# A change to a kernel

A Trainium2 kernel in Tile for eight cores. Each change is traced through the code before it is run; then its result is given, and at the end why.

## The inputs

From the reference program:

~~~python
D_MODEL = 1024
BATCH = 1
SEQ = 512
DEPTH = 2
GRID_W = 64
MEM_LEN = 256
EPS = 1e-6
NA_HEADS = 8
NA_HEAD_DIM = 64
NA_WIN_H_MAX = 8
NA_WIN_W = 16
NA_WIDTH = NA_HEADS * NA_HEAD_DIM
MLA_HEADS = 8
MLA_Q_RANK = 384
MLA_KV_RANK = 256
MLA_NOPE = 64
MLA_ROPE = 32
MLA_V = 64
MLA_QK = MLA_NOPE + MLA_ROPE
MLA_WIDTH = MLA_HEADS * MLA_V
MLA_Q_BLOCK = 128
ROPE_BASE = 10000.0
ROPE_AXIS_FREQS = MLA_ROPE // 4
MIX_WIDTH = NA_WIDTH + MLA_WIDTH
IN_COLS = 3 * NA_WIDTH + MLA_Q_RANK + MLA_KV_RANK + MLA_ROPE
MEM_HEADS = 4
MEM_HEAD_DIM = 128
MEM_WIDTH = MEM_HEADS * MEM_HEAD_DIM
D_FF = 2816
CONV_W = 3
kernel_name = "hybrid_natten_mla_memory_convffn_encoder"
_drawn_inputs = setup_float32
def setup_float32(seed: int = 0) -> dict:
    key = jax.random.key(0)
    ks = iter(jax.random.split(key, 32))
    L = DEPTH
    return {
        "x": jax.random.normal(next(ks), (BATCH, SEQ, D_MODEL), jnp.float32),
        "mem": jax.random.normal(next(ks), (BATCH, MEM_LEN, D_MODEL), jnp.float32),
        "mix_norm_g": _g(next(ks), (L, D_MODEL)),
        "w_in": _w(next(ks), (L, D_MODEL, IN_COLS), D_MODEL),
        "na_q_g": _g(next(ks), (L, NA_HEAD_DIM)),
        "na_k_g": _g(next(ks), (L, NA_HEAD_DIM)),
        "na_rpb": 0.02 * jax.random.normal(next(ks), (L, NA_HEADS, 2 * NA_WIN_H_MAX - 1, 2 * NA_WIN_W - 1), jnp.float32),
        "q_lat_g": _g(next(ks), (L, MLA_Q_RANK)),
        "kv_lat_g": _g(next(ks), (L, MLA_KV_RANK)),
        "w_uq": _w(next(ks), (L, MLA_Q_RANK, MLA_HEADS * MLA_QK), MLA_Q_RANK),
        "w_ukv": _w(next(ks), (L, MLA_KV_RANK, MLA_HEADS * (MLA_NOPE + MLA_V)), MLA_KV_RANK),
        "mla_q_g": _g(next(ks), (L, MLA_QK)),
        "mla_k_g": _g(next(ks), (L, MLA_QK)),
        "grp_out_g": _g(next(ks), (L, MIX_WIDTH)),
        "w_out": _w(next(ks), (L, MIX_WIDTH, D_MODEL), MIX_WIDTH),
        "mem_norm_g": _g(next(ks), (L, D_MODEL)),
        "mem_tok_norm_g": _g(next(ks), (L, D_MODEL)),
        "mem_w_q": _w(next(ks), (L, D_MODEL, MEM_WIDTH), D_MODEL),
        "mem_w_kv": _w(next(ks), (L, D_MODEL, 2 * MEM_WIDTH), D_MODEL),
        "mem_q_g": _g(next(ks), (L, MEM_HEAD_DIM)),
        "mem_k_g": _g(next(ks), (L, MEM_HEAD_DIM)),
        "mem_w_o": _w(next(ks), (L, MEM_WIDTH, D_MODEL), MEM_WIDTH),
        "ffn_norm_g": _g(next(ks), (L, D_MODEL)),
        "ffn_w_up": _w(next(ks), (L, D_MODEL, 2 * D_FF), D_MODEL),
        "ffn_conv_w": _w(next(ks), (L, CONV_W, 2 * D_FF), CONV_W),
        "ffn_conv_b": 0.02 * jax.random.normal(next(ks), (L, 2 * D_FF), jnp.float32),
        "ffn_w_down": _w(next(ks), (L, D_FF, D_MODEL), D_FF),
    }
def setup_float32(seed=0):
    import zlib
    import numpy as np
    out = dict(_drawn_inputs(seed))
    spreads = {}
    factors = {'na_q_g': 5.543,
     'na_k_g': 4.835,
     'na_rpb': 5.629,
     'q_lat_g': 5.516,
     'kv_lat_g': 2.904,
     'mla_q_g': 5.724,
     'mla_k_g': 5.662,
     'mem_norm_g': 8.0,
     'mem_tok_norm_g': 8.0,
     'mem_q_g': 8.0,
     'mem_k_g': 8.0,
     'ffn_norm_g': 3.941,
     'ffn_conv_b': 3.518}
    for name, (base, spread) in spreads.items():
        noise = np.random.default_rng([zlib.crc32(name.encode()), seed]).standard_normal(out[name].shape)
        drawn = base * np.exp(spread * noise) if base else spread * noise
        out[name] = __import__('jax').numpy.asarray(drawn.astype(out[name].dtype))
    for name, factor in factors.items():
        out[name] = (out[name] * factor).astype(out[name].dtype)
    return out
def setup_inputs():
    return {k: jnp.asarray(v).astype(jnp.bfloat16) for k, v in setup_float32(0).items()}
~~~

## The kernel

This version passes the check below. Parts that the changes do not touch are left out, as marked.

~~~python
import ml_dtypes
import numpy as np
from concourse import bass, mybir
BF = mybir.dt.bfloat16
F16 = mybir.dt.float16
F32 = mybir.dt.float32
F32R = mybir.dt.float32r
ACTF = mybir.ActivationFunctionType
OP = mybir.AluOpType
AX = mybir.AxisListType
GROUPS = [list(range(8))]
EPS = 1e-6
# ... lines 13 to 16 left out
def _consts():
# ... lines 18 to 22 left out
    cs = np.ones((128, 512), np.float32)
# ... lines 24 to 45 left out
    mats = np.concatenate([ident, anti, ones, blk, o96, dup, swp], 1)
    oh = np.zeros((8, 16, 128), np.float32)
    for c in range(16):
        for r_ in range(8):
            oh[r_, c, c * 8 + r_] = 1
    masks = np.zeros((128, 3, 32, 8), np.float32)
    for qp in range(128):
        cq = 15 - qp // 8
        for var, base in enumerate((16, 0, 48)):
            ca = base + cq
            lo = min(max(ca - 8, 0), 48)
            for ck in range(32):
                ka = base - 8 + ck
                if not (lo <= ka < lo + 16):
                    masks[qp, var, ck] = NEG
    return cs, mats, masks.reshape(128, 768), oh.reshape(8, 2048)
class K:
    pass
def kernel(tc, ins, outs):
    nc = tc.nc
    out = outs[0]
# ... lines 67 to 77 stand in the diff
    tt = nc.vector.tensor_tensor
    stt = nc.vector.scalar_tensor_tensor
    ts = nc.vector.tensor_scalar
    with (
        tc.sbuf_pool(name="cst", bufs=1) as cst,
        tc.sbuf_pool(name="wts", bufs=1) as wts,
        tc.sbuf_pool(name="w16", bufs=3) as w16,
        tc.sbuf_pool(name="w1", bufs=1) as w1,
        tc.sbuf_pool(name="b8", bufs=2) as b8,
        tc.sbuf_pool(name="b4", bufs=2) as b4,
        tc.sbuf_pool(name="t2", bufs=4) as t2,
        tc.sbuf_pool(name="fa", bufs=6) as fa,
        tc.sbuf_pool(name="ha", bufs=6) as ha,
        tc.sbuf_pool(name="sm", bufs=4) as sm,
        tc.sbuf_pool(name="xp", bufs=2) as xp,
        tc.psum_pool(name="ps", bufs=8) as pp,
    ):
        def ps(name):
# ... lines 96 to 122 stand in the diff
        for l in range(2):
            pd = nc.dram_tensor(f"rpbpad{l}", [1, 512], BF)
            gp(out=pd[:], in_=zpad[:])
            gp(out=pd[0:1, PAD:PAD + 465], in_=ins["na_rpb"][l].rearrange("h a b -> h (a b)"))
            tp_ = ha.tile([8, 288], BF, name=f"TP{l}", tag="h")
            gp(out=tp_[:, 0:264], in_=bass.AP(pd, PAD - 8, [[31, 8], [1, 264]]))
# ... lines 129 to 145 stand in the diff
            gp(out=GS[56 + 8 * l:64 + 8 * l, 0:64], in_=ins["grp_out_g"][l, 0:512].rearrange("(k p) -> k p", p=64))
# ... lines 147 to 153 stand in the diff
        m16 = cst.tile([128, 3, 128], F16, name="m16")
        nc.vector.tensor_copy(m16[:], mats[:, 0:3, :])
        ident16, anti16, ones16 = m16[:, 0, :], m16[:, 1, :], m16[:, 2, :]
        mr = cst.tile([128, 3, 128], F32R, name="mr")
        nc.vector.tensor_copy(mr[:], mats[:, 2:5, :])
        onesR, blkR, o96R = mr[:, 0, :], mr[:, 1, :], mr[:, 2, :]
        xps = pp.tile([128, 8, 64], BF, name="xps", tag="ps")
        for k in range(8):
# ... lines 162 to 200 stand in the diff
                bp = pp.tile([128, 8, 32], F32, name="bp", tag="ps")
                for c in range(16):
                    src = TP[l][:, c:c + 248].rearrange("j (r e) -> j r e", e=31)
                    win = bass.AP(src.tensor, src.offset, [src.ap[0], (31, 8), (1, 32)])
                    mm(bp[:], oh[:, c, :], win, start=c == 0, stop=c == 15)
                bm = cst.tile([128, 3, 32, 8], F16, name=f"BM{l}")
                for v in range(3):
                    tt(bm[:, v], bp[:].rearrange("p r c -> p c r"), masks[:, v], OP.add)
                BM.append(bm)
        def load_weights(l):
# ... lines 211 to 254 stand in the diff
            M.tok = b4.tile([128, 2, 1024], BF, name="memtok", tag="b4")
            nc.sync.dma_start(out=M.tok[:], in_=ins["mem"][0].rearrange("(b p) d -> p b d", p=128))
            M.w = wts.tile([128, 8, 2, 128], BF, name="memw", tag="wmo")
            src = ins["mem_w_kv"].rearrange("l (k p) (h n) -> l p k h n", p=128, h=2)
            for h in range(2):
                nc.sync.dma_start(
                    out=M.w[:, :, h, :],
                    in_=src[bass.ds(pid // 4, 1), :, :, h, bass.ds((pid % 4) * 128, 128)].rearrange("l p k n -> (l p) k n"))
        epsc = cst.tile([128, 1], F32, name="epsc")
        nc.vector.memset(epsc[:], EPS)
        def nparts(o):
            return 0
        def rstd(o, i):
            n = o.shape[0]
            base = nparts(o)
            act(o, i, ACTF.Ln, bias=epsc[base:base + n, :])
            act(o, o, ACTF.Exp, scale=-0.5)
        def hilo(dst_hi, dst_lo, src):
            act(dst_hi, src, ACTF.Copy)
            if dst_lo is not None:
                tt(dst_lo, src, dst_hi, OP.subtract)
        def xnorm(xT, grow, lo, nm):
            sq = fa.tile([128, 8, 64], F32R, name="sq" + nm, tag="f")
            act(sq[:], xT[:], ACTF.Square, scale=1.0 / 32.0)
            st = ps("st" + nm)
            for k in range(8):
                mm(st[:, 0:64], onesR, sq[:, k, :], start=k == 0, stop=k == 7)
# ... lines 282 to 288 stand in the diff
                tt(hi[:], xg[:], rb, OP.mult)
                return [hi]
            tt(xg[:], xg[:], rb, OP.mult)
            lot = ha.tile([128, 8, 64], F16, name="lo" + nm, tag="h")
            hilo(hi[:], lot[:], xg[:])
            return [hi, lot]
        def mem_kv():
            mT = b8.tile([128, 8, 256], F32, name="mT", tag="b8")
            for kk in range(2):
# ... lines 298 to 304 stand in the diff
            st = ps("mst")
            for k in range(8):
                mm(st[:, 0:256], onesR, sq[:, k, :], start=k == 0, stop=k == 7)
            r = fa.tile([128, 256], F32, name="mr_", tag="f")
            rstd(r[:], st[:, 0:256])
            tt(mT[:], mT[:], GB[:, 48:56].unsqueeze(2).to_broadcast([128, 8, 256]), OP.mult)
            tt(mT[:], mT[:], r[:].unsqueeze(1).to_broadcast([128, 8, 256]), OP.mult)
            hi = b4.tile([128, 8, 256], F16, name="mhi", tag="b4")
            lo = b4.tile([128, 8, 256], F16, name="mlo", tag="b4")
            hilo(hi[:], lo[:], mT[:])
            snd = t2.tile([128, 768], F16, name="msnd", tag="t2")
            kp = ps("mkp")
            for k in range(8):
                for i, h in enumerate((hi, lo)):
                    mm(kp[:, 0:256], M.w[:, k, 0, :], h[:, k, :], start=k == 0 and i == 0, stop=k == 7 and i == 1)
            sk = fa.tile([128, 256], F32R, name="msk", tag="f")
            act(sk[:], kp[:, 0:256], ACTF.Square, scale=128 ** -0.5)
            st2 = ps("mst2")
            mm(st2[:, 0:256], onesR, sk[:], start=True, stop=True)
            rk = fa.tile([128, 256], F32, name="mrk", tag="f")
            rstd(rk[:], st2[:, 0:256])
            kf = fa.tile([128, 256], F32, name="mkf", tag="f")
            tt(kf[:], kp[:, 0:256], rk[:], OP.mult)
            hilo(snd[:, 0:256], snd[:, 256:512], kf[:])
            vp = ps("mvp")
            for b in range(2):
                for k in range(8):
                    for i, h in enumerate((hi, lo)):
                        mm(vp[:, b * 128:(b + 1) * 128], h[:, k, b * 128:(b + 1) * 128], M.w[:, k, 1, :], start=k == 0 and i == 0, stop=k == 7 and i == 1)
            nc.vector.tensor_copy(snd[:, 512:768], vp[:, 0:256])
            M.kv = w1.tile([128, 8, 768], F16, name="memkv")
            bcast([(M.kv[:], snd[:], dict(repeat="R p f -> S p R f"))])
        def bcast(items):
            with tc.collective(replica_groups=GROUPS, shared_outs=[o for o, _, _ in items], sems=len(items)) as cc:
                incs = [cc.remote_dma_broadcast_einops(o, i, remote_sem=s, **kw) for (o, i, kw), s in zip(items, cc.sems)]
                for (o, _, _), n, s in zip(items, incs, cc.sems):
                    cc.wait_inc(s, n, acquire=[o])
        def residual(xT, p, nm):
            xn = xp.tile([128, 8, 64], F32, name="xT" + nm, tag="xT")
            tt(xn[:], xT[:], p[:].rearrange("p (k t) -> p k t", k=8), OP.add)
            return xn
        def layer(l, xT, W):
            HL = l == 0
            npart = 2 if HL else 1
# ... lines 349 to 360 left out
            for k in range(8):
                for hh in h:
                    mm(krp[64:128, 0:64], W.lat[:, k, 640:704], hh[:, k, :], start=n == 0, stop=n == 8 * npart - 1)
                    n += 1
            lsq = fa.tile([128, 5, 64], F32R, name="lsq", tag="f")
            act(lsq[:, 0:3, :], lps[:, 0:192].rearrange("p (m t) -> p m t", m=3), ACTF.Square, scale=384 ** -0.5)
            act(lsq[:, 3:5, :], lps[:, 192:320].rearrange("p (m t) -> p m t", m=2), ACTF.Square, scale=1.0 / 16.0)
            lst = ps("lst")
            for mchunk in range(3):
                mm(lst[:, 0:64], onesR, lsq[:, mchunk, :], start=mchunk == 0, stop=mchunk == 2)
            for mchunk in range(3, 5):
                mm(lst[:, 64:128], onesR, lsq[:, mchunk, :], start=mchunk == 3, stop=mchunk == 4)
            lr = sm.tile([128, 2, 64], F32, name="lr", tag="s")
            rstd(lr[:], lst[:, 0:128].rearrange("p (a t) -> p a t", a=2))
            lat32 = fa.tile([128, 5, 64], F32, name="lat32", tag="f")
            for mchunk in range(5):
                gcol = 72 + 3 * l + mchunk if mchunk < 3 else 78 + 2 * l + mchunk - 3
                stt(lat32[:, mchunk, :], lps[:, mchunk * 64:(mchunk + 1) * 64], GA[:, gcol:gcol + 1], lr[:, 0 if mchunk < 3 else 1, :], OP.mult, OP.mult)
            lat = [ha.tile([128, 5, 64], F16, name="lath", tag="h")]
# ... lines 380 to 392 stand in the diff
            zst = ps("zst")
# ... lines 394 to 407 stand in the diff
                for k in range(8):
                    for hh in h:
                        mm(vps[64 * g:64 * g + 64, 0:256], hh[:, k, :], W.v[:, k, g * 256:(g + 1) * 256], start=n == 0, stop=n == 8 * npart - 1)
                        n += 1
            sv = w1.tile([64, 2, 8, npart, 64], F16, name="sv" + t, tag="sv")
            def vout(p, which):
                for g in range(2):
                    src = p[64 * g:64 * g + 64, 0:256].rearrange("p (h d) -> p h d", h=4)
                    act(sv[:, which, 4 * g:4 * g + 4, 0, :], src, ACTF.Copy)
                    if HL:
                        tt(sv[:, which, 4 * g:4 * g + 4, 1, :], src, sv[:, which, 4 * g:4 * g + 4, 0, :], OP.subtract)
            vout(vps, 0)
            qp = ps("qp")
            for hd in range(8):
# ... lines 422 to 428 stand in the diff
                n = 0
                for k in range(2):
                    for la in lat:
                        mm(kp[0:64, hd * 64:(hd + 1) * 64], W.ukv[:, k, hd, 0:64], la[:, 3 + k, :], start=n == 0, stop=n == 2 * npart - 1)
                        n += 1
            vlp = ps("vlp")
            for g in range(2):
                n = 0
                for k in range(2):
                    for la in lat:
                        mm(vlp[64 * g:64 * g + 64, 0:256], la[:, 3 + k, :], W.ukv[:, k, 4 * g:4 * g + 4, 64:128], start=n == 0, stop=n == 2 * npart - 1)
                        n += 1
            vout(vlp, 1)
            qsq = fa.tile([128, 512], F32R, name="qsq", tag="f")
            act(qsq[:], qp[:], ACTF.Square, scale=96 ** -0.5)
            ksq = fa.tile([128, 8, 64], F32R, name="ksq", tag="f")
            act(ksq[0:64], kp[0:64, :].rearrange("p (h t) -> p h t", h=8), ACTF.Square, scale=96 ** -0.5)
            act(ksq[64:128], krp[64:128, 0:64].unsqueeze(1).to_broadcast([64, 8, 64]), ACTF.Square, scale=96 ** -0.5)
            qst = ps("qst")
            mm(qst[:], o96R, qsq[:], start=True, stop=True)
# ... lines 449 to 458 left out
            sml = b4.tile([128, 8, 2 * npart, 64], F16, name="sml" + t, tag="b4")
            q32 = fa.tile([128, 8, 64], F32, name="q32", tag="f")
            tt(q32[:], qp[:].rearrange("p (h t) -> p h t", h=8), Tq[l][:].unsqueeze(1).to_broadcast([128, 8, 64]), OP.mult)
            k32 = fa.tile([128, 8, 64], F32, name="k32", tag="f")
            kd = k32 if HL else None
            kq_ = k32[:] if HL else sml[:, :, 1, :]
            tt(kq_[0:64], kp[0:64, :].rearrange("p (h t) -> p h t", h=8), kr[0:64], OP.mult)
            tt(kq_[64:128], krr[64:128, 0:64].unsqueeze(1).to_broadcast([64, 8, 64]), kr[64:128], OP.mult)
            if HL:
                tt(q32[:], q32[:], qr[:].rearrange("p (h t) -> p h t", h=8), OP.mult)
                hilo(sml[:, :, 0, :], sml[:, :, 1, :], q32[:])
                hilo(sml[:, :, 2, :], sml[:, :, 3, :], k32[:])
            else:
                tt(sml[:, :, 0, :], q32[:], qr[:].rearrange("p (h t) -> p h t", h=8), OP.mult)
            rml = b4.tile([128, 2 * npart, 8, 64], F16, name="rml" + t, tag="b4")
            vna = w1.tile([64, npart, 8, 128], F16, name="vna" + t, tag="vna")
            nc.gpsimd.memset(vna[:, 0, :, 64:128], 1.0)
            vml = w1.tile([128, npart, 4, 128], F16, name="vml" + t, tag="vml")
            nc.gpsimd.memset(vml[:, 0, :, 0:64], 1.0)
# ... lines 478 to 492 stand in the diff
                nk = (s1 - s0 + 1) * 64
                var, off = ((1, 8) if b == 0 else (2, 0) if b == 3 else (0, 0))
                sp = ps("sna_")
                pairs = [(0, 0), (1, 0), (0, 1)] if HL else [(0, 0)]
                mm(sp[:, 0:nk], anti16, BM[l][:, var, off:off + nk // 8, :], start=True, stop=False)
                for i, (qa, ka) in enumerate(pairs):
                    mm(sp[:, 0:nk], qna[:, qa, 2 * b:2 * b + 2, :].rearrange("p r t -> p (r t)"), kna[:, ka, s0:s1 + 1, :], start=False, stop=i == len(pairs) - 1)
                nm_ = sm.tile([128, 1], F32, name="nmx", tag="s")
                nc.vector.tensor_reduce(nm_[:], sp[:, 0:nk], AX.X, OP.max, negate=True)
                P = ha.tile([128, 256], F16, name="Pna", tag="h")
                act(P[:, 0:nk], sp[:, 0:nk], ACTF.Exp, bias=nm_[:])
                tp = pp.tile([64, 4, 128], F16, name="tna", tag="ps")
                for j in range(nk // 64):
                    nc.tensor.transpose(tp[:, j, :], P[:, j * 64:(j + 1) * 64], ident16)
                PT = ha.tile([64, 4, 128], F16, name="PTna", tag="h")
                nc.vector.tensor_copy(PT[:, 0:nk // 64, :], tp[:, 0:nk // 64, :])
                n = 0
                for a in range(npart):
                    for j in range(nk // 64):
                        mm(ona[:, b * 128:(b + 1) * 128], vna[:, a, s0 + j, :], PT[:, j, :], start=n == 0, stop=n == npart * (nk // 64) - 1)
# ... lines 513 to 519 left out
            for b in range(4):
                sp = ps("sml_")
                pairs = [(0, 2), (1, 2), (0, 3)] if HL else [(0, 1)]
                for i, (qa, ka) in enumerate(pairs):
                    mm(sp[:], rml[:, qa, 2 * b:2 * b + 2, :].rearrange("p r t -> p (r t)"), rm(ka), start=i == 0, stop=i == len(pairs) - 1)
                nm_ = sm.tile([128, 1], F32, name="nmx", tag="s")
                nc.vector.tensor_reduce(nm_[:], sp[:], AX.X, OP.max, negate=True)
                P = ha.tile([128, 512], F16, name="Pml", tag="h")
                act(P[:], sp[:], ACTF.Exp, bias=nm_[:])
                tp = pp.tile([128, 4, 128], F16, name="tml", tag="ps")
                for j in range(4):
                    nc.tensor.transpose(tp[:, j, :], P[:].rearrange("p (k j) -> p j k", j=4)[:, j, :], ident16)
                PT = ha.tile([128, 4, 128], F16, name="PTml", tag="h")
                act(PT[:], tp[:], ACTF.Copy)
                n = 0
                for a in range(npart):
                    for j in range(4):
                        mm(oml[:, b * 128:(b + 1) * 128], vml[:, a, j, :], PT[:, j, :], start=n == 0, stop=n == npart * 4 - 1)
                        n += 1
            rs2 = fa.tile([128, 512], F32, name="rs2", tag="f")
            nc.vector.reciprocal(rs2[64:128, :], oml[0:64, :])
# ... lines 541 to 546 stand in the diff
            for k in range(8):
                mm(ost[:, 0:64], blkR, osq[:, k, :], start=k == 0, stop=k == 7)
            orr = sm.tile([128, 64], F32, name="orr", tag="s")
            rstd(orr[:], ost[:, 0:64])
            og = fa.tile([128, 8, 64], F32, name="og", tag="f")
            tt(og[:], ro[:], GB[:, 56 + 8 * l:64 + 8 * l].unsqueeze(2).to_broadcast([128, 8, 64]), OP.mult)
            oh = [ha.tile([128, 8, 64], F16, name="oh", tag="h")]
            ob = orr[:].unsqueeze(1).to_broadcast([128, 8, 64])
            if HL:
                oh.append(ha.tile([128, 8, 64], F16, name="ol", tag="h"))
                tt(og[:], og[:], ob, OP.mult)
                hilo(oh[0][:], oh[1][:], og[:])
            else:
                tt(oh[0][:], og[:], ob, OP.mult)
            def proj(w, nk, rhs, nm):
                p = ps(nm)
                for mchunk in range(8):
                    n = 0
                    for k in range(nk):
                        for hh in rhs:
# ... lines 567 to 569 left out
            xT = residual(xT, proj(W.out, 8, oh, "yo"), "b" + t)
# ... lines 571 to 584 left out
            mq = [ha.tile([128, 256], F16, name="mqh", tag="h")]
            if HL:
                mq32 = fa.tile([128, 256], F32, name="mq32", tag="f")
                mq.append(ha.tile([128, 256], F16, name="mql", tag="h"))
# ... lines 589 to 593 left out
            for hp in range(2):
                for e in range(2):
                    hd = 2 * hp + e
# ... lines 597 to 612 left out
            mo = ps("mo")
# ... lines 614 to 623 left out
            xT = residual(xT, proj(W.mo, 4, [om], "ymo"), "c" + t)
# ... lines 625 to 628 left out
            for m in range(3):
                mp = 128 if m < 2 else 96
                conv = []
                for half in range(2):
                    up = ps("up")
# ... lines 634 to 647 left out
                    stt(c3[0:mp, :], ub[0:mp, 16:528], cw[:, 2:3], c2[0:mp, :], OP.mult, OP.add)
                    conv.append(c3)
                th = fa.tile([128, 512], F32, name="th", tag="f")
                act(th[0:mp, :], conv[0][0:mp, :], ACTF.Exp, scale=-1.0)
                p2 = fa.tile([128, 512], F32, name="p2", tag="f")
                ts(th[0:mp, :], th[0:mp, :], 1.0, None, OP.add)
                nc.vector.reciprocal(th[0:mp, :], th[0:mp, :])
                tt(p2[0:mp, :], th[0:mp, :], conv[0][0:mp, :], OP.mult)
                sa = ha.tile([128, 8, 64], F16, name="sa", tag="h")
                tt(sa[0:mp].rearrange("p s t -> p (s t)"), p2[0:mp, :], conv[1][0:mp, :], OP.mult)
                ra = w1.tile([128, 8, 64], F16, name="ra", tag=f"ra{m}")
                bcast([(ra[0:mp], sa[0:mp], dict(rearrange="R p S f -> S p R f"))])
                racts.append(ra)
            yd = ps("yd")
            for mchunk in range(8):
                n = 0
                for m in range(3):
                    mp = 128 if m < 2 else 96
                    for r_ in range(8):
                        mm(yd[:, mchunk * 64:(mchunk + 1) * 64], W.dn[m][0:mp, r_, mchunk * 128:(mchunk + 1) * 128], racts[m][0:mp, r_, :], start=n == 0, stop=n == 23)
# ... lines 668 to 675 stand in the diff
        od = out[0].rearrange("(r q c) d -> c r q d", r=8, c=8)
        for g in range(2):
            fp = ps("fp")
            for k in range(4):
                nc.tensor.transpose(fp[0:64, k * 128:(k + 1) * 128], xT[:, g * 4 + k, :], identf)
            ob16 = t2.tile([64, 512], BF, name="ob16", tag="t2")
            nc.vector.tensor_copy(ob16[:], fp[0:64, :])
            eo = b8.tile([64, 8, 512], BF, name="eo", tag="b8")
            bcast([(eo[:], ob16[:], dict(repeat="R p f -> S p R f"))])
            for cl in range(8):
                nc.sync.dma_start(out=od[cl, :, :, g * 512:(g + 1) * 512], in_=eo[cl * 8:(cl + 1) * 8])
~~~

## The check

Each version is built for the chip and then run in the instruction-level simulator with its race detector on. The run must end, and the outputs must be finite and agree with the reference within bounds. A version can fail by a data race, a semaphore race, a deadlock, NaN or inf, wrong values, a read of memory that it has not written, or a refusal by the build. The simulator fills memory that was never written with NaN and refuses most reads of bytes that still belong to an earlier tile. Tile gives a tile its slot at its first write; tiles of one tag take their slots in the order in which the code first writes them, while other ready work may be reordered; a deadlock over slots is found when the kernel is built.

## Change 1, to the kernel above

~~~diff
--- before.py
+++ after.py
@@ -67,11 +67,11 @@
     ins = {n: v[:] for n, v in ins.items()}
     cs_np, mats_np, masks_np, oh_np = _consts()
     cs_d = nc.inline_tensor(cs_np, name="c_cs")
-    mats_d = nc.inline_tensor(mats_np, name="c_mats")
-    masks_d = nc.inline_tensor(masks_np, name="c_masks")
+    mats_d = nc.inline_tensor(mats_np.astype(ml_dtypes.bfloat16), name="c_mats")
+    masks_d = nc.inline_tensor(masks_np.astype(ml_dtypes.bfloat16), name="c_masks")
     oh_d = nc.inline_tensor(oh_np.astype(ml_dtypes.bfloat16), name="c_oh")
-    idb_d = nc.inline_tensor(np.eye(128).astype(ml_dtypes.bfloat16), name="c_idb")
     pid = nc.sync.partition_id()
+    pida = nc.scalar.partition_id()
     nc.scalar.preload_act_table_set("natural_log_exp_and_others")
     mm = nc.tensor.matmul
     act = nc.scalar.activation
@@ -96,27 +96,28 @@
             return pp.tile([128, 512], F32, name=name, tag="ps")
         xtok = t2.tile([64, 1024], BF, name="xtok", tag="t2")
         xsrc = ins["x"][0].rearrange("(r c) d -> c r d", c=64)
-        for cl in range(8):
-            nc.sync.dma_start(out=xtok[cl * 8:(cl + 1) * 8, :], in_=xsrc[bass.ds(pid * 8 + cl, 1), :, :].rearrange("c r d -> (c r) d"))
+        for cl in range(4):
+            for eng, pe_, c_ in ((nc.sync, pid, cl), (nc.scalar, pida, cl + 4)):
+                eng.dma_start(out=xtok[c_ * 8:(c_ + 1) * 8, :], in_=xsrc[bass.ds(pe_ * 8 + c_, 1), :, :].rearrange("c r d -> (c r) d"))
         gd = nc.scalar.dma_start
-        identb = cst.tile([128, 128], BF, name="identb")
-        gd(out=identb[:], in_=idb_d[:])
+        gp = nc.gpsimd.dma_start
+        GM = w1.tile([16, 128], BF, name="GM")
+        gp(out=GM[:], in_=ins["mix_norm_g"].rearrange("l (k p) -> (l k) p", p=128))
+        mats = cst.tile([128, 7, 128], BF, name="mats")
+        gd(out=mats[:], in_=mats_d[:].rearrange("p (m c) -> p m c", m=7))
+        identb = mats[:, 0, :]
         GR = w1.tile([128, 128], BF, name="GR")
         nc.vector.memset(GR[:], 0.0)
         GS = w1.tile([128, 128], BF, name="GS")
         nc.vector.memset(GS[:], 0.0)
-        mats = b8.tile([128, 7, 128], F32, name="mats", tag="b8")
-        gd(out=GR[0:16, :], in_=ins["mix_norm_g"].rearrange("l (k p) -> (l k) p", p=128))
-        gd(out=mats[:], in_=mats_d[:].rearrange("p (m c) -> p m c", m=7))
-        gp = nc.gpsimd.dma_start
         gp(out=GR[72:78, :], in_=ins["q_lat_g"].rearrange("l (k p) -> (l k) p", p=128))
         gp(out=GR[78:82, :], in_=ins["kv_lat_g"].rearrange("l (k p) -> (l k) p", p=128))
-        gd(out=GR[82:84, 0:64], in_=ins["na_q_g"])
-        gd(out=GR[84:86, 0:64], in_=ins["na_k_g"])
         gp(out=GR[90:92, 0:96], in_=ins["mla_q_g"])
         gp(out=GR[92:94, 0:96], in_=ins["mla_k_g"])
+        for a in range(2):
+            gp(out=GR[82:84, a * 64:a * 64 + 64], in_=ins["na_q_g"])
+            gp(out=GR[84:86, a * 64:a * 64 + 64], in_=ins["na_k_g"])
         cs = cst.tile([128, 64], F32, name="cs")
-        nc.sync.dma_start(out=cs[:], in_=cs_d[:, bass.ds(pid * 64, 64)])
         TP = []
         zpad = ha.tile([1, 512], BF, name="zpad", tag="h")
         nc.vector.memset(zpad[:], 0.0)
@@ -129,17 +130,18 @@
             TP.append(tp_)
         oh = b4.tile([8, 16, 128], BF, name="oh", tag="b4")
         gp(out=oh[:], in_=oh_d[:].rearrange("j (c q) -> j c q", c=16))
-        masks = b4.tile([128, 3, 32, 8], F32, name="masks", tag="b4")
+        masks = b4.tile([128, 3, 32, 8], BF, name="masks", tag="b4")
         gp(out=masks[:], in_=masks_d[:].rearrange("p (v c r) -> p v c r", v=3, r=8))
-        nc.sync.dma_start(out=GS[48:56, :], in_=ins["mem_tok_norm_g"].rearrange("l (k p) -> (l k) p", p=128)[bass.ds((pid // 4) * 8, 8), :])
         CR = w1.tile([16, 384], BF, name="CR")
         nc.vector.memset(CR[:], 0.0)
-        for l in range(2):
-            for j in range(3):
-                nc.sync.dma_start(out=CR[l * 8 + 2 * j:l * 8 + 2 * j + 2, 0:352],
-                                  in_=ins["ffn_conv_w"][l, j].rearrange("(h c) -> h c", h=2)[:, bass.ds(pid * 352, 352)])
-            nc.sync.dma_start(out=CR[l * 8 + 6:l * 8 + 8, 0:352],
-                              in_=ins["ffn_conv_b"][l].rearrange("(h c) -> h c", h=2)[:, bass.ds(pid * 352, 352)])
+        def late_vectors():
+            nc.sync.dma_start(out=GS[48:56, :], in_=ins["mem_tok_norm_g"].rearrange("l (k p) -> (l k) p", p=128)[bass.ds((pid // 4) * 8, 8), :])
+            for l in range(2):
+                for j in range(3):
+                    nc.sync.dma_start(out=CR[l * 8 + 2 * j:l * 8 + 2 * j + 2, 0:352],
+                                      in_=ins["ffn_conv_w"][l, j].rearrange("(h c) -> h c", h=2)[:, bass.ds(pid * 352, 352)])
+                nc.sync.dma_start(out=CR[l * 8 + 6:l * 8 + 8, 0:352],
+                                  in_=ins["ffn_conv_b"][l].rearrange("(h c) -> h c", h=2)[:, bass.ds(pid * 352, 352)])
         gp(out=GS[16:32, :], in_=ins["mem_norm_g"].rearrange("l (k p) -> (l k) p", p=128))
         gp(out=GS[32:48, :], in_=ins["ffn_norm_g"].rearrange("l (k p) -> (l k) p", p=128))
         for l in range(2):
@@ -147,7 +149,8 @@
             gp(out=GS[56 + 8 * l:64 + 8 * l, 64:128], in_=ins["grp_out_g"][l, 512:1024].rearrange("(k p) -> k p", p=64))
         gp(out=GS[86:88, :], in_=ins["mem_q_g"])
         gp(out=GS[88:90, :], in_=ins["mem_k_g"])
-        keep = cst.tile([128, 2, 128], F32, name="keep")
+        keep = cst.tile([128, 3, 128], F32, name="keep")
+        nc.vector.tensor_copy(keep[:, 2, :], mats[:, 6, :])
         nc.vector.tensor_copy(keep[:, 0, :], mats[:, 0, :])
         nc.vector.tensor_copy(keep[:, 1, :], mats[:, 5, :])
         identf = keep[:, 0, :]
@@ -162,39 +165,45 @@
             nc.tensor.transpose(xps[:, k, :], xtok[:, k * 128:(k + 1) * 128], identb[0:64, 0:64])
         xT = xp.tile([128, 8, 64], F32, name="xT", tag="xT")
         nc.vector.tensor_copy(xT[:], xps[:])
-        gps = pp.tile([128, 128], BF, name="gps", tag="ps")
-        nc.tensor.transpose(gps[:], GR[:], identb[:])
+        gmp = pp.tile([128, 16], BF, name="gmp", tag="ps")
+        nc.tensor.transpose(gmp[:], GM[:], identb[0:16, 0:16])
+        GX = cst.tile([128, 16], F32, name="GX")
+        nc.vector.tensor_copy(GX[:], gmp[:])
         GA = cst.tile([128, 128], F32, name="GA")
-        nc.vector.tensor_copy(GA[:], gps[:])
-        gsw = pp.tile([128, 4], F32, name="gsw", tag="ps")
-        mm(gsw[:], mats[:, 6, :], GA[:, 90:94], start=True, stop=True)
-        nc.vector.tensor_copy(GA[:, 90:94], gsw[:])
-        gps2 = pp.tile([128, 128], BF, name="gps2", tag="ps")
-        nc.tensor.transpose(gps2[:], GS[:], identb[:])
         GB = cst.tile([128, 128], F32, name="GB")
-        nc.vector.tensor_copy(GB[:], gps2[:])
-        cps = pp.tile([128, 3, 16], BF, name="cps", tag="ps")
-        for m in range(3):
-            nc.tensor.transpose(cps[:, m, :], CR[:, m * 128:(m + 1) * 128], identb[0:16, 0:16])
         C = cst.tile([128, 3, 16], F32, name="C")
-        nc.vector.tensor_copy(C[:], cps[:])
         Cv = C[:].rearrange("p m (l j h) -> p l h m j", l=2, j=4)
         gna, gmem, Tq, Tk = [], [], [], []
-        for l in range(2):
-            a = cst.tile([128, 1], F32, name=f"gna{l}")
-            nc.vector.memset(a[:], 1.0)
-            stt(a[0:64, :], GA[0:64, 82 + l:83 + l], 0.125, GA[0:64, 84 + l:85 + l], OP.mult, OP.mult)
-            gna.append(a)
-            b = cst.tile([128, 1], F32, name=f"gmem{l}")
-            stt(b[:], GB[:, 86 + l:87 + l], 128 ** -0.5, GB[:, 88 + l:89 + l], OP.mult, OP.mult)
-            gmem.append(b)
-            q = cst.tile([128, 64], F32, name=f"Tq{l}")
-            ts(q[:], cs[:], GA[:, 90 + l:91 + l], 96 ** -0.5, OP.mult, OP.mult)
-            ts(q[0:64, :], q[0:64, :], GA[0:64, 92 + l:93 + l], None, OP.mult)
-            Tq.append(q)
-            k_ = cst.tile([128, 64], F32, name=f"Tk{l}")
-            ts(k_[:], cs[:], GA[:, 92 + l:93 + l], None, OP.mult)
-            Tk.append(k_)
+        def gains_a():
+            gps = pp.tile([128, 128], BF, name="gps", tag="ps")
+            nc.tensor.transpose(gps[:], GR[:], identb)
+            nc.vector.tensor_copy(GA[:], gps[:])
+            gsw = pp.tile([128, 4], F32, name="gsw", tag="ps")
+            mm(gsw[:], keep[:, 2, :], GA[:, 90:94], start=True, stop=True)
+            nc.vector.tensor_copy(GA[:, 90:94], gsw[:])
+            for l in range(2):
+                a = cst.tile([128, 1], F32, name=f"gna{l}")
+                stt(a[:], GA[:, 82 + l:83 + l], 0.125, GA[:, 84 + l:85 + l], OP.mult, OP.mult)
+                gna.append(a)
+                q = cst.tile([128, 64], F32, name=f"Tq{l}")
+                ts(q[:], cs[:], GA[:, 90 + l:91 + l], 96 ** -0.5, OP.mult, OP.mult)
+                ts(q[0:64, :], q[0:64, :], GA[0:64, 92 + l:93 + l], None, OP.mult)
+                Tq.append(q)
+                k_ = cst.tile([128, 64], F32, name=f"Tk{l}")
+                ts(k_[:], cs[:], GA[:, 92 + l:93 + l], None, OP.mult)
+                Tk.append(k_)
+        def gains_b():
+            gps2 = pp.tile([128, 128], BF, name="gps2", tag="ps")
+            nc.tensor.transpose(gps2[:], GS[:], identb)
+            nc.vector.tensor_copy(GB[:], gps2[:])
+            cps = pp.tile([128, 3, 16], BF, name="cps", tag="ps")
+            for m in range(3):
+                nc.tensor.transpose(cps[:, m, :], CR[:, m * 128:(m + 1) * 128], identb[0:16, 0:16])
+            nc.vector.tensor_copy(C[:], cps[:])
+            for l in range(2):
+                b = cst.tile([128, 1], F32, name=f"gmem{l}")
+                stt(b[:], GB[:, 86 + l:87 + l], 128 ** -0.5, GB[:, 88 + l:89 + l], OP.mult, OP.mult)
+                gmem.append(b)
         BM = []
         def bias_tables():
             for l in range(2):
@@ -211,44 +220,57 @@
             W = K()
             d = nc.sync.dma_start
             wi = ins["w_in"][l].rearrange("(k p) n -> p k n", p=128)
+            if l == 0:
+                d2 = d
+            else:
+                d2 = d
             W.lat = wts.tile([128, 8, 704], BF, name="wlat")
-            d(out=W.lat[:, :, 0:672], in_=wi[:, :, 1536:2208])
-            W.qk = wts.tile([128, 8, 8, 2, 64], BF, name="wqk")
-            for k in range(8):
-                for a in range(2):
-                    d(out=W.qk[:, k, :, a, :], in_=wi[:, k, a * 512:(a + 1) * 512].rearrange("p (h c) -> p h c", h=8))
-            W.v = wts.tile([128, 8, 512], BF, name="wv", tag="wvq")
-            d(out=W.v[:], in_=wi[:, :, 1024:1536])
-            W.uq = wts.tile([128, 3, 8, 128], BF, name="wuq")
-            uq = ins["w_uq"][l].rearrange("(k p) (h c) -> p k h c", p=128, c=96)
-            for k in range(3):
-                d(out=W.uq[:, k, :, 0:96], in_=uq[:, k])
+            for k in range(0, 8, 2):
+                d(out=W.lat[:, k:k + 2, 0:672], in_=wi[:, k:k + 2, 1536:2208])
+            if l == 0:
+                d(out=cs[:], in_=cs_d[:, bass.ds(pid * 64, 64)])
+            W.uq = wts.tile([128, 3, 768], BF, name="wuq")
+            d(out=W.uq[:], in_=ins["w_uq"][l].rearrange("(k p) n -> p k n", p=128))
             W.ukv = wts.tile([128, 2, 8, 128], BF, name="wukv")
             d(out=W.ukv[:].rearrange("p k h c -> p k (h c)"), in_=ins["w_ukv"][l].rearrange("(k p) n -> p k n", p=128))
+            W.qk = wts.tile([128, 8, 1024], BF, name="wqk")
+            for k in range(0, 8, 2):
+                d(out=W.qk[:, k:k + 2], in_=wi[:, k:k + 2, 0:1024])
+            W.v = wts.tile([128, 8, 512], BF, name="wv", tag="wvq")
+            for k in range(0, 8, 4):
+                d(out=W.v[:, k:k + 4], in_=wi[:, k:k + 4, 1024:1536])
             nc.gpsimd.tensor_copy(W.lat[:, :, 672:688], W.lat[:, :, 656:672])
             nc.gpsimd.tensor_copy(W.lat[:, :, 688:704], W.lat[:, :, 640:656])
+            W.uqs = wts.tile([128, 3, 8, 32], BF, name="wuqs")
+            uqv = W.uq[:].rearrange("p k (h c) -> p k h c", h=8)
             for k in range(3):
-                nc.gpsimd.tensor_copy(W.uq[:, k, :, 96:112], W.uq[:, k, :, 80:96])
-                nc.gpsimd.tensor_copy(W.uq[:, k, :, 112:128], W.uq[:, k, :, 64:80])
+                nc.gpsimd.tensor_copy(W.uqs[:, k, :, 0:16], uqv[:, k, :, 80:96])
+                nc.gpsimd.tensor_copy(W.uqs[:, k, :, 16:32], uqv[:, k, :, 64:80])
             if l == 0:
                 load_mem()
+                late_vectors()
             W.out = w16.tile([128, 8, 1024], BF, name="wout", tag="w16")
             wo = ins["w_out"][l]
-            d(out=W.out[0:64], in_=wo[0:512].rearrange("(r p) n -> p r n", p=64))
-            d(out=W.out[64:128], in_=wo[512:1024].rearrange("(r p) n -> p r n", p=64))
+            for r_ in range(0, 8, 2):
+                for hf in range(2):
+                    d(out=W.out[64 * hf:64 * hf + 64, r_:r_ + 2], in_=wo[512 * hf + 64 * r_:512 * hf + 64 * r_ + 128].rearrange("(r p) n -> p r n", p=64))
             W.mq = wts.tile([128, 8, 512], BF, name="wmq", tag="wvq")
-            d(out=W.mq[:], in_=ins["mem_w_q"][l].rearrange("(k p) n -> p k n", p=128))
+            for k in range(0, 8, 2):
+                d(out=W.mq[:, k:k + 2], in_=ins["mem_w_q"][l].rearrange("(k p) n -> p k n", p=128)[:, k:k + 2])
             W.mo = wts.tile([128, 4, 1024], BF, name="wmo", tag="wmo")
-            d(out=W.mo[:], in_=ins["mem_w_o"][l].rearrange("(k p) n -> p k n", p=128))
+            for k in range(4):
+                d(out=W.mo[:, k], in_=ins["mem_w_o"][l].rearrange("(k p) n -> p k n", p=128)[:, k])
             W.up = wts.tile([128, 8, 2, 352], BF, name="wup")
             up = ins["ffn_w_up"][l].rearrange("(k p) (h n) -> p k h n", p=128, h=2)
-            for h in range(2):
-                d(out=W.up[:, :, h, :], in_=up[:, :, h, bass.ds(pid * 352, 352)])
+            for k in range(0, 8, 2):
+                for h in range(2):
+                    d(out=W.up[:, k:k + 2, h, :], in_=up[:, k:k + 2, h, bass.ds(pid * 352, 352)])
             W.dn = [w16.tile([128, 8, 1024], BF, name=f"wdn{m}", tag="w16") for m in range(3)]
             dn = ins["ffn_w_down"][l].rearrange("(r q) n -> q r n", q=352)
             for m in range(3):
                 mp = 128 if m < 2 else 96
-                d(out=W.dn[m][0:mp], in_=dn[m * 128:m * 128 + mp])
+                for r_ in range(8):
+                    d(out=W.dn[m][0:mp, r_], in_=dn[m * 128:m * 128 + mp, r_])
             return W
         M = K()
         def load_mem():
@@ -282,7 +304,7 @@
             r = sm.tile([128, 64], F32, name="r" + nm, tag="s")
             rstd(r[:], st[:, 0:64])
             xg = fa.tile([128, 8, 64], F32, name="xg" + nm, tag="f")
-            tt(xg[:], xT[:], (GA if grow < 16 else GB)[:, grow:grow + 8].unsqueeze(2).to_broadcast([128, 8, 64]), OP.mult)
+            tt(xg[:], xT[:], (GX if grow < 16 else GB)[:, grow:grow + 8].unsqueeze(2).to_broadcast([128, 8, 64]), OP.mult)
             hi = ha.tile([128, 8, 64], F16, name="hi" + nm, tag="h")
             rb = r[:].unsqueeze(1).to_broadcast([128, 8, 64])
             if not lo:
@@ -298,7 +320,7 @@
                 mps = pp.tile([128, 4, 256], BF, name="mps", tag="ps")
                 for k in range(4):
                     for b in range(2):
-                        nc.tensor.transpose(mps[:, k, b * 128:(b + 1) * 128], M.tok[:, b, (kk * 4 + k) * 128:(kk * 4 + k + 1) * 128], identb[:])
+                        nc.tensor.transpose(mps[:, k, b * 128:(b + 1) * 128], M.tok[:, b, (kk * 4 + k) * 128:(kk * 4 + k + 1) * 128], identb)
                 nc.vector.tensor_copy(mT[:, kk * 4:kk * 4 + 4, :], mps[:])
             sq = b8.tile([128, 8, 256], F32R, name="msq", tag="b8")
             act(sq[:], mT[:], ACTF.Square, scale=1.0 / 32.0)
@@ -380,13 +402,14 @@
             if HL:
                 lat.append(ha.tile([128, 5, 64], F16, name="latl", tag="h"))
             hilo(lat[0][:], lat[1][:] if HL else None, lat32[:])
+            if HL:
+                bias_tables()
             zp = ps("zp")
-            for hd in range(8):
+            for m in range(8):
                 n = 0
                 for k in range(8):
-                    wv = W.qk[:, k, hd].rearrange("p a d -> p (a d)")
                     for hh in h:
-                        mm(zp[:, hd * 64:(hd + 1) * 64], wv, hh[:, k, :], start=n == 0, stop=n == 8 * npart - 1)
+                        mm(zp[:, m * 64:(m + 1) * 64], W.qk[:, k, m * 128:(m + 1) * 128], hh[:, k, :], start=n == 0, stop=n == 8 * npart - 1)
                         n += 1
             zsq = fa.tile([128, 512], F32R, name="zsq", tag="f")
             act(zsq[:], zp[:], ACTF.Square, scale=0.125)
@@ -394,14 +417,23 @@
             mm(zst[:], blkR, zsq[:], start=True, stop=True)
             zr = fa.tile([128, 512], F32, name="zr", tag="f")
             rstd(zr[:], zst[:])
-            sna = t2.tile([128, 8, npart, 64], F16, name="sna" + t, tag="t2")
+            sna = t2.tile([64, 4, 2, 2, npart, 64], F16, name="sna" + t, tag="t2")
+            zp3 = zp[:].rearrange("p (a b) -> p a b", a=8)
+            zr3 = zr[:].rearrange("p (a b) -> p a b", a=8)
             if HL:
-                z32 = fa.tile([128, 8, 64], F32, name="z32", tag="f")
-                stt(z32[:].rearrange("p a b -> p (a b)"), zp[:], gna[l][:], zr[:], OP.mult, OP.mult)
-                hilo(sna[:, :, 0, :], sna[:, :, 1, :], z32[:])
+                z32 = fa.tile([128, 2, 4, 64], F32, name="z32", tag="f")
+                stt(z32[:, 0], zp3[:, 0:4], gna[l][:], zr3[:, 0:4], OP.mult, OP.mult)
+                tt(z32[:, 1], zp3[:, 4:8], zr3[:, 4:8], OP.mult)
+                for b in range(2):
+                    pr = slice(64 * b, 64 * b + 64)
+                    for q in range(2):
+                        hilo(sna[:, :, b, q, 0, :], sna[:, :, b, q, 1, :], z32[pr, q])
             else:
-                stt(sna[:, :, 0, :], zp[:].rearrange("p (a b) -> p a b", a=8), gna[l][:], zr[:].rearrange("p (a b) -> p a b", a=8), OP.mult, OP.mult)
-            rna = t2.tile([128, npart, 8, 64], F16, name="rna" + t, tag="t2")
+                for b in range(2):
+                    pr = slice(64 * b, 64 * b + 64)
+                    stt(sna[:, :, b, 0, 0, :], zp3[pr, 0:4], gna[l][pr, :], zr3[pr, 0:4], OP.mult, OP.mult)
+                    tt(sna[:, :, b, 1, 0, :], zp3[pr, 4:8], zr3[pr, 4:8], OP.mult)
+            rna = t2.tile([64, 2, npart, 8, 64], F16, name="rna" + t, tag="t2")
             vps = ps("vps")
             for g in range(2):
                 n = 0
@@ -422,7 +454,12 @@
                 n = 0
                 for k in range(3):
                     for la in lat:
-                        mm(qp[:, hd * 64:(hd + 1) * 64], W.uq[:, k, hd, :], la[:, k, :], start=n == 0, stop=n == 3 * npart - 1)
+                        mm(qp[0:96, hd * 64:(hd + 1) * 64], W.uq[:, k, hd * 96:(hd + 1) * 96], la[:, k, :], start=n == 0, stop=n == 3 * npart - 1)
+                        n += 1
+                n = 0
+                for k in range(3):
+                    for la in lat:
+                        mm(qp[96:128, hd * 64:(hd + 1) * 64], W.uqs[:, k, hd, :], la[:, k, :], start=n == 0, stop=n == 3 * npart - 1, tile_position=(0, 96))
                         n += 1
             kp = ps("kp")
             for hd in range(8):
@@ -478,15 +515,13 @@
             if HL:
                 nc.gpsimd.memset(vna[:, 1, :, 64:128], 0.0)
                 nc.gpsimd.memset(vml[:, 1, :, 0:64], 0.0)
-            bcast([(rna[:], sna[:], dict(rearrange="R p S a t -> S p a R t")),
+            bcast([(rna[:].rearrange("p q a r t -> p (q a) r t"), sna[:].rearrange("p m b q a t -> p (m b) (q a) t"), dict(rearrange="R p S a t -> S p a R t")),
                    (vna[:, :, :, 0:64], sv[:, 0], dict(rearrange="R p S a t -> S p a R t"))])
             bcast([(rml[:], sml[:], dict(rearrange="R p S a t -> S p a R t")),
                    *((vml[:, a, :, 64:128], sv[:, 1, :, a, :], dict(rearrange="R (a b) S f -> S (R a) b f", sizes=dict(a=16, b=4))) for a in range(npart))])
             so = t2.tile([128, 8, 64], F32 if HL else F16, name="so" + t, tag="t2")
             sof = so[:].rearrange("p s t -> p (s t)")
-            kna = t2.tile([64, npart, 8, 64], F16, name="kna" + t, tag="t2")
-            nc.vector.tensor_copy(kna[:], rna[64:128])
-            qna = rna[0:64]
+            qna, kna = rna[:, 0], rna[:, 1]
             ona = ps("ona")
             for b in range(4):
                 s0, s1 = max(2 * b - 1, 0), min(2 * b + 2, 7)
@@ -541,6 +576,9 @@
             tt(sof[64:128, :], oml[64:128, :], rs2[64:128, :], OP.mult)
             ro = t2.tile([128, 8, 64], F32 if HL else F16, name="ro" + t, tag="t2")
             bcast([(ro[:], so[:], dict(rearrange="R p S f -> S p R f"))])
+            if HL:
+                gains_b()
+                mem_kv()
             osq = fa.tile([128, 8, 64], F32R, name="osq", tag="f")
             act(osq[:], ro[:], ACTF.Square, scale=512 ** -0.5)
             ost = ps("ost")
@@ -668,8 +706,7 @@
                         n += 1
             return residual(xT, yd, "d" + t)
         W0 = load_weights(0)
-        bias_tables()
-        mem_kv()
+        gains_a()
         xT = layer(0, xT, W0)
         W1 = load_weights(1)
         xT = layer(1, xT, W1)
~~~

### Trace

1. Hunks in order.
   - Constants: `mats`, `masks` become BF; `idb_d` goes; `pida` is added.
   - Loads: `xtok` is split over two queues. `GM` is new, `mats` moves from b8 to cst, `identb` becomes a view of it, `cs` is written later, `na_*_g` is duplicated. `late_vectors` is deferred and `keep` has 3 planes.
   - Gains: `GX`, `gains_a`, `gains_b`.
   - Weights: split loads, `W.qk` [128,8,1024], `W.uq` unpadded, `W.uqs` new.
   - Layer: `bias_tables` moves into layer 0, `zp` is in natural column order, `sna`/`rna` have 64 partitions and a q/k dimension, `qp` has two groups, `kna` goes, `gains_b` and `mem_kv` run after the `ro` broadcast.

2. Are the new names written before use? `GM` is filled by `gp(out=GM[:], ...)` with 2*8 = 16 rows, all of `GM`, before its transpose; `GX` receives `gmp`. `cs` is written in `load_weights(0)`, which runs before `gains_a()`. `GS[48:56]` and `CR` are written by `late_vectors`, inside that call, before `gains_b()`. Rows 0:16 of `GR` hold the memset zero, and `xnorm` with `grow < 16` reads `GX`. `keep[:, 2, :]` is copied before the `gsw` matmul. Nothing is unwritten here.

3. Do the column groups of `zp` pair correctly? `W.qk` column m*128 + p is, for m = 0, heads 0 and 1 of q; m = 3 gives heads 6 and 7; m = 4 starts k at column 512. Partition halves are the two heads of a pair, so `blkR`, if it is the 64-block matrix its name says (its lines are left out), still sums one head. `zp3[:, 0:4]` is q and `zp3[:, 4:8]` is k. `sna[:, m, b, q]` then flattens `(m b)` to head 2m + b, eight heads, matching `S`. `rna[:, 0]` is q and `rna[:, 1]` is k, each [64, npart, 8, 64]. The indices agree.

4. Is the split `qp` legal in PSUM? The first group writes partitions 0 to 95, the second 96 to 127 with `tile_position=(0, 96)`. The Trainium skill's PSUM page says a first matmul clears bits over the bank in the quadrants it writes: quadrants 0 to 2, then 3. No group is open across another in one quadrant. The uqs columns 80:96 then 64:80 reproduce the old rotated copy. This closes.

5. New operands in `hilo(sna[:, :, b, q, 0, :], sna[:, :, b, q, 1, :], z32[pr, q])`. For b = 1, pr = 64:128. The ACTIVATE has one tensor input at 64 and output at 0. The next line is `tt(dst_lo, src, dst_hi, OP.subtract)`: src is `z32[64:128]`, SBUF partition 64; dst_hi is `sna`, SBUF partition 0. Both are SBUF tensor inputs with different start partitions. The Trainium skill's VectorE page states that the compiler back end compares these for `tensor_tensor` and refuses with NCC_IBIR297. For b = 0 both start at 0. In layer 1 the inputs are `zp3[pr]`, `gna[l][pr]` and `zr3[pr]`, all with the same start. So layer 0, b = 1, q = 0 and 1, holds two operands that, by that page, the back end does not accept. Tile orders the later VectorE work against the hang, but that does not alter the operands.

6. Does t2 grow? `sna` in layer 0 is 4*2*2*2*64 elements * 2 B = 4096 B per partition; the old one was 8*2*64*2 = 2048. `rna` is 2*2*8*64*2 = 4096; it was 2048. The other printed t2 tiles are `xtok` 2048, `msnd` 1536, `so` and `ro` 2048, `ob16` 1024. A slot is sized to the largest tile, and bufs = 4, so t2 goes from 8192 to 16384. Using 64 partitions saves nothing per partition.

7. Total over printed tiles, in bytes per partition.
   - wts: 11264 + 16384 + 8192 + 4608 + 1536 + 4096 + 8192 + 11264 = 65536.
   - w16: 3*16384 = 49152. b8: 2*8192 = 16384. b4: 2*4096 = 8192. t2: 16384.
   - fa: 6*2048 = 12288. ha: 6*1024 = 6144. sm: 4*512 = 2048. xp: 2*2048 = 4096.
   - w1: 256*3 + 768 + 4096 + 4096 + 2048 + 12288 + 3072 = 27136.
   - cst: mats 1792, keep 1536, m16 768, mr 1536, cs 256, GX 64, GA and GB 1024, C 192, BM 3072, Tq and Tk 1024, small columns 20: 11284.
   - Sum: 218644.

8. Against what limit? The Trainium skill's SBUF page gives 224 KiB active, less 16 KiB of descriptor scratch: about 208 KiB. The sum exceeds it by about 5,800, and left-out tiles can only add. Does the passing version fit by the same sum? Subtract 8192 (t2), 1792 (mats), 512 (keep), 64 (GX), 256 (GM) and add 256 (`identb`): 208084, which leaves about 4,700. The removed `kna` and the b8 `mats` free no slot, since those pools keep other full-size tiles. The limit falls between the two versions.

9. Do slots of b4 (bufs = 2) still turn over? First writes in order: `oh`, `masks`, `memtok` (in `load_weights(0)`), `sml`, `rml`. `bias_tables` frees the first two, so `memtok` and `sml` hold both slots. `rml` needs one. `sml` is read by the broadcast that writes `rml`. `memtok` is read by the transposes in `mem_kv`, which write `mps` under tag "ps". Could those run early? Tag "ps" is first written in code order, and `sml_` comes before `mps`; `sml_` reads `rml`. So `rml` waits for `memtok`, `memtok` for `mps`, `mps` for `sml_`, `sml_` for `rml`: a cycle. The previous code ran `mem_kv()` before the layer.

10. Remaining places. `W.mo` shares tag "wmo" with `memw`, so its sync-queue loads sit until `mem_kv` has run; `late_vectors` and `W.out` are issued ahead of it. TP tiles hold two h slots until `bias_tables`; with `hi`, `lo`, `lath`, `latl` that is six of six once `zpad` is read, which fits.

11. Weighing. Three faults stand on every schedule: pools beyond the usable SBUF, a slot cycle on b4, and, by the VectorE page, an operand pair the back end does not accept. All are met before any simulated step. The space total depends on tile sizes, tags and `bufs`, and is expected to be met no later than the ordering of instructions that would expose the cycle; the operand check comes at lowering. The Trainium skill does not say which of the builder's checks runs first. The forecast is a refusal for space, with the b4 deadlock as the closest alternative.

Verdict before the run: the build refuses it (chance of passing: 3 in 100).

### Result

The version was refused by the build.

~~~text
ValueError: Not enough space for pool "sm" with 2 kb per partition, max_allocated=0 in MemoryType.SB. There was 0.1875 kb per partition left
Pool allocated at kernel.py:102
~~~

## Trying a fix

Steps 6 to 8 found it: "sm" needs 2 kb with 0.1875 kb left, and xp needs at least 4 more, because t2 doubled to 16384 bytes. Moving sna and rna to b8 frees 8192. Step 9's memtok moves to w16; step 5's operands are aligned.

~~~diff
--- before.py
+++ after.py
@@ -275,5 +275,5 @@
         M = K()
         def load_mem():
-            M.tok = b4.tile([128, 2, 1024], BF, name="memtok", tag="b4")
+            M.tok = w16.tile([128, 2, 1024], BF, name="memtok", tag="w16")
             nc.sync.dma_start(out=M.tok[:], in_=ins["mem"][0].rearrange("(b p) d -> p b d", p=128))
             M.w = wts.tile([128, 8, 2, 128], BF, name="memw", tag="wmo")
@@ -418,15 +418,15 @@
             zr = fa.tile([128, 512], F32, name="zr", tag="f")
             rstd(zr[:], zst[:])
-            sna = t2.tile([64, 4, 2, 2, npart, 64], F16, name="sna" + t, tag="t2")
+            sna = b8.tile([64, 4, 2, 2, npart, 64], F16, name="sna" + t, tag="b8")
             zp3 = zp[:].rearrange("p (a b) -> p a b", a=8)
             zr3 = zr[:].rearrange("p (a b) -> p a b", a=8)
             if HL:
-                z32 = fa.tile([128, 2, 4, 64], F32, name="z32", tag="f")
-                stt(z32[:, 0], zp3[:, 0:4], gna[l][:], zr3[:, 0:4], OP.mult, OP.mult)
-                tt(z32[:, 1], zp3[:, 4:8], zr3[:, 4:8], OP.mult)
                 for b in range(2):
                     pr = slice(64 * b, 64 * b + 64)
+                    z32 = fa.tile([64, 2, 4, 64], F32, name="z32", tag="f")
+                    stt(z32[:, 0], zp3[pr, 0:4], gna[l][pr, :], zr3[pr, 0:4], OP.mult, OP.mult)
+                    tt(z32[:, 1], zp3[pr, 4:8], zr3[pr, 4:8], OP.mult)
                     for q in range(2):
-                        hilo(sna[:, :, b, q, 0, :], sna[:, :, b, q, 1, :], z32[pr, q])
+                        hilo(sna[:, :, b, q, 0, :], sna[:, :, b, q, 1, :], z32[:, q])
             else:
                 for b in range(2):
@@ -434,5 +434,5 @@
                     stt(sna[:, :, b, 0, 0, :], zp3[pr, 0:4], gna[l][pr, :], zr3[pr, 0:4], OP.mult, OP.mult)
                     tt(sna[:, :, b, 1, 0, :], zp3[pr, 4:8], zr3[pr, 4:8], OP.mult)
-            rna = t2.tile([64, 2, npart, 8, 64], F16, name="rna" + t, tag="t2")
+            rna = b8.tile([64, 2, npart, 8, 64], F16, name="rna" + t, tag="b8")
             vps = ps("vps")
             for g in range(2):
~~~

Over the printed tiles the shortfall was 5952 bytes; 8192 are freed, leaving 2240 less what left-out tiles take. In b8 the order sna, rna, mT, msq only waits for earlier uses. With memtok in w16, wdn1 waits for mem_kv, as W.mo already does, and rml finds a b4 slot. Each z32 half starts at partition 0, like sna. Left-out tiles in b8 or w16, or an unseen fault in the reordered layer, remain the risk. Chance of passing: 77 in 100.

The patched version passed the check.

The run confirms that the pools fit and that the order builds and runs in the simulator; it was not run on a chip. The patch cures the fault for the check and keeps the q/k layout. The patched version makes the `memtok` move and the `z32` rewrite together with the space cure, so its pass proves neither step 9 nor step 5. `mT` now waits for `sna` or `rna`, and `wdn1` for `memtok`. Setting `t2` to `bufs=2` would free the same 8192 bytes, but no run shows whether that order builds.

## Why change 1 failed

A pool takes its largest tile per tag times `bufs`, and all SBUF pools open at the same time must fit together in the about 208 KiB that the Trainium skill's SBUF page leaves usable. Before the change, `t2` tiles of 2048 bytes left room for every pool. Tiles that move to `b8` add nothing, because its slots are already 8192 bytes for `eo`.

On a chip. The build refuses this version, so no program exists and nothing reaches a chip.

The trace in hindsight. The forecast was right, and steps 6 to 8 decided it: the doubled `t2` slot and the byte sum.

Step 7 is short in "small columns 20": five [128, 1] tiles, if each is padded to 32 bytes, take 160. The printed tiles and the message still differ by a little.

Step 5's operand pair and step 9's `b4` cycle were never reached, since space was refused first. The patched version removes both together with the space fault, so its pass shows neither that they would have been refused nor that they were harmless. Step 11's "Three faults stand on every schedule" is therefore shown for one of them only.

Step 3 rested on the left-out lines of `blkR`.

To carry over. When a change gives a tile more bytes per partition, as folding two partition halves into the free dimension does, see whether it is now the largest of its tag. If so, multiply its size by its tag's `bufs` and re-add all SBUF pools open at the same time against the usable SBUF, slot padding included; if not, the pool does not grow.
